# A change to a kernel

A Trainium2 kernel in Tile. Each change is traced through the code before it is run; then its result is given, and at the end why.

## The inputs

From the reference program:

~~~python
D_MODEL = 1024
BATCH = 1
SEQ = 256
DEPTH = 2
CTX_LEN = 256
GRID_W = 64
RMS_EPS = 1e-6
MLA_HEADS = 8
MLA_Q_LORA = 384
MLA_KV_LORA = 256
MLA_NOPE = 64
MLA_ROPE = 32
MLA_V = 64
MLA_QK = MLA_NOPE + MLA_ROPE
ROPE_PAIRS = MLA_ROPE // 4
ROPE_BASE = 10000.0
Q_BLOCK = 128
LRU_WIDTH = 512
LRU_BLOCKS = 8
LRU_BLOCK_DIM = LRU_WIDTH // LRU_BLOCKS
LRU_C = 8.0
LRU_CONV = 4
EVEN_SPLITS = (MLA_Q_LORA, MLA_Q_LORA + MLA_KV_LORA, MLA_Q_LORA + MLA_KV_LORA + MLA_ROPE, MLA_Q_LORA + MLA_KV_LORA + MLA_ROPE + LRU_WIDTH)
EVEN_IN = MLA_Q_LORA + MLA_KV_LORA + MLA_ROPE + 2 * LRU_WIDTH
EVEN_MIX = MLA_HEADS * MLA_V + LRU_WIDTH
HY_WIDTH = D_MODEL
HY_ORDER = 2
HY_CONV = 3
HY_BANDS = 16
HY_EMB = 2 * HY_BANDS + 1
HY_HIDDEN = 64
N_EXPERTS = 16
N_GROUPS = 4
EXPERTS_PER_GROUP = N_EXPERTS // N_GROUPS
TOP_K = 2
EXPERT_FF = 512
N_EVEN = (DEPTH + 1) // 2
N_ODD = DEPTH // 2
kernel_name = 'hybrid_mla_rglru_hyena_moe_dit'
~~~

The reference program's inputs, by name, type and shape:

~~~text
x: float32 [1, 256, 1024]
c: float32 [1, 1024]
ctx: float32 [1, 256, 1024]
c_ctx: float32 [1024]
ada_w: float32 [2, 1024, 6144]
ada_b: float32 [2, 6144]
norm1_g: float32 [2, 1024]
norm2_g: float32 [2, 1024]
final_g: float32 [1024]
ev_w_in: float32 [1, 1024, 1696]
mla_q_norm_g: float32 [1, 384]
mla_kv_norm_g: float32 [1, 256]
mla_w_uq: float32 [1, 384, 768]
mla_w_ukv: float32 [1, 256, 1024]
lru_conv_w: float32 [1, 4, 512]
lru_conv_b: float32 [1, 512]
lru_w_a: float32 [1, 2, 8, 64, 64]
lru_b_a: float32 [1, 2, 512]
lru_w_x: float32 [1, 2, 8, 64, 64]
lru_b_x: float32 [1, 2, 512]
lru_lambda: float32 [1, 2, 512]
ev_w_out: float32 [1, 1024, 1024]
od_w_in: float32 [1, 1024, 3072]
hy_conv_w: float32 [1, 3, 3072]
hy_conv_b: float32 [1, 3072]
hy_w1: float32 [1, 33, 64]
hy_b1: float32 [1, 64]
hy_freq1: float32 [1, 64]
hy_w2: float32 [1, 64, 64]
hy_b2: float32 [1, 64]
hy_freq2: float32 [1, 64]
hy_w3: float32 [1, 64, 4096]
hy_decay: float32 [1, 4, 1024]
hy_skip: float32 [1, 2, 1024]
od_w_out: float32 [1, 1024, 1024]
router_w: float32 [1024, 16]
router_b: float32 [16]
moe_w1: float32 [2, 16, 1024, 512]
moe_w3: float32 [2, 16, 1024, 512]
moe_w2: float32 [2, 16, 512, 1024]
~~~

## The kernel

This version passes the check below. Parts that the changes do not touch are left out, as marked.

~~~python
import math
from contextlib import ExitStack
import numpy as np
import concourse.bass as bass
import concourse.tile as tile
from concourse import mybir
F32 = mybir.dt.float32
I32 = mybir.dt.int32
F32R = mybir.dt.float32r
BF16 = mybir.dt.bfloat16
AF = mybir.ActivationFunctionType
OP = mybir.AluOpType
PSUM = bass.MemoryType.PSUM
D = 1024
KD = 8
NT = 256
# ... lines 17 to 19 left out
NW = 9
# ... lines 21 to 36 left out
ORDER = ("", "", "", "")
UXL = 1
RC = 0
XC = (1, 0, 1, 1)
BT3 = 0
FJ = ((0, 1, 1), (0, 1, 1), (1, 0, 1), (1, 2, 3), (0, 3, 3), (2, 0, 2), (2, 1, 1), (2, 4, 1))
E2 = 2
BGA = 0
SEQ = 'u0 u1 g0 u2 g1 r0 u3 b1 b3 b2 b1 g2 b1 k0 s0 k1 b1 g3 b1 k2 r2 k3 b4 s1 h0 b2 s2 n R V k4 s3 K k5 v0 m b3 b1 b2 Q b1 v1 b1 v2 b2 h1 b3 x0 e x1 v3'
ATT = (2, 2, 2, 2, 4, 3, 1, 2, 3, 5)
OUTB = (9, 0, 6, 8)
NORM = 'AD'
FILLS = 40
# ... lines 50 to 64 left out
PK, NPK = _layout([
    ("c", 8), ("cc", 8), ("n1", 16), ("n2", 16), ("qn", 3), ("kvn", 2), ("cw", 16), ("cb", 4),
    ("ba", 8), ("bx", 8), ("lam", 8), ("hw", 72), ("hb", 24), ("rb", 16), ("rw", 128), ("adab", 96),
    ("dec", 32), ("skip", 16), ("b1", 1), ("f1", 1), ("b2", 1), ("f2", 1), ("w1", 64), ("w2", 64)])
KC, NKC = _layout([
    ("ident", 128), ("tri", 128), ("selrow", 128), ("selc", 2), ("iota", CAP), ("lt", 16), ("cos", 32), ("sin", 32)])
def _pack_params(v):
# ... lines 72 to 100 left out
    cols("w2", np.asarray(v["hy_w2"])[0])
    return pk
def _shape_constants():
# ... lines 104 to 106 left out
    kc[:, KC["ident"]:KC["ident"] + 128] = np.eye(128)
# ... lines 108 to 128 left out
    for fn in (np.cos, np.sin):
        for par in range(2):
            dft.append(fn(th[par::2]))
    for fn in (np.cos, np.sin):
        for par in range(2):
            dft.append(fn(th[par::2]).T / 256.0)
    dft = np.ascontiguousarray(np.stack(dft, axis=1).reshape(128, 8 * 128).astype(f32))
    return kc, hc, dft
def build(tc, A, dbg=None, stop=None, cap=CAP):
    nc = tc.nc
    V, S, G, T = nc.vector, nc.scalar, nc.gpsimd, nc.tensor
# ... lines 140 to 142 left out
        if dbg is not None and name in dbg:
            nc.sync.dma_start(dbg[name], ap)
    kp = es.enter_context(tc.tile_pool(name="keep", bufs=1))
    wp = es.enter_context(tc.tile_pool(name="wring", bufs=NW))
    pp = es.enter_context(tc.tile_pool(name="psum", bufs=8, space=PSUM))
    hp = es.enter_context(tc.tile_pool(name="eights", bufs=1))
    cnt = [0]
    def nm(s):
        cnt[0] += 1
        return f"{s}_{cnt[0]}"
    def ps():
        return pp.tile([128, 512], F32, tag="ps", name=nm("ps"))
    def eight(n="sp", *shape, dt=F32):
        t = hp.tile([128, 2048], dt, tag="sp", name=nm(n), bufs=N8)
        if len(shape) == 2:
            t = t.rearrange("p (a b) -> p a b", a=shape[0])
        return t
    def ring(n, **dims):
        t = wp.tile([128, 2048], F32R, tag="w", name=nm(n))
# ... lines 162 to 164 left out
    def plan(key, src, shape):
        if key not in index:
            index[key] = len(order)
            order.append((key, src, shape))
    def emit(n):
        for _ in range(n):
            if emitted[0] < len(order):
# ... lines 172 to 174 left out
                t = apart[i]() if i in apart else wp.tile([128, 2048], F32, tag="w", name=nm("w"))
# ... lines 176 to 183 left out
    def mat(src, r0, nk, c0, nf):
        return src[r0:r0 + nk * 128, c0:c0 + nf].rearrange("(k p) f -> p k f", p=128)
    def plan_ada(l, s, halves=(0, 1)):
        for a in range(2 * halves[0], 2 * halves[-1] + 2):
            hf, kk = a % 2, a // 2
            plan(("ada", l, s, hf, kk), mat(A["ada_w"][l], kk * 512, 4, s * D + hf * 512, 512), (128, 4, 512))
    xp = []
    w_in = A["ev_w_in"][0]
    for hf in range(2):
        for s in range(2):
            for kk in range(2):
                plan(("ada", 0, s, hf, kk), mat(A["ada_w"][0], kk * 512, 4, s * D + hf * 512, 512), (128, 4, 512))
# ... lines 196 to 206 left out
    plan("ukv", mat(A["mla_w_ukv"][0], 0, 2, 0, 1024), (128, 2, 1024))
    plan_ada(0, 4)
    for kk, nk in ((0, 2), (2, 1)):
        plan(("uq", kk), mat(A["mla_w_uq"][0], kk * 128, nk, 0, 768), (128, nk, 768))
# ... lines 211 to 213 left out
    for k0 in range(0, 8, 2):
        plan(("wo", k0), mat(A["ev_w_out"][0], k0 * 128, 2, 0, 1024), (128, 2, 1024))
# ... lines 216 to 223 left out
    def moe_tiles(l):
        for j in range(8):
            for nme in ("w1", "w3"):
                for kk in range(2):
                    for e in (2 * j, 2 * j + 1):
                        yield ((nme, l, e, kk), mat(A["moe_" + nme][l, e], kk * 512, 4, 0, 512), (128, 4, 512))
            for h in range(2):
                for e in (2 * j, 2 * j + 1):
                    w2 = A["moe_w2"][l, e]
                    if j < 7:
                        yield (("w2", l, e, h), mat(w2, h * 256, 2, 0, 1024), (128, 2, 1024))
                    elif h == 0:
                        yield (("w2", l, e, 0), mat(w2, 0, 4, 0, 512), (128, 4, 512))
            if j == 7:
                for h in range(2):
                    for e in (14, 15):
                        yield (("w2", l, e, 1 + h), mat(A["moe_w2"][l, e], h * 256, 2, 512, 512), (128, 2, 512))
    plan_moe(0)
    for n in range(6):
        if n in EARLY:
            plan_moe(1, EARLY[n])
        for kk in range(2):
            plan(("odin", n, kk), mat(A["od_w_in"][0], kk * 512, 4, n * 512, 512), (128, 4, 512))
# ... lines 247 to 249 left out
    for k0 in range(0, 8, 2):
        plan(("odo", k0), mat(A["od_w_out"][0], k0 * 128, 2, 0, 1024), (128, 2, 1024))
    plan_moe(1)
    for i, t in enumerate(moe_tiles(1)):
        a = WHERE[i % len(WHERE)]
        if a != "w":
            apart[index[t[0]]] = eight if a == "e" else lambda: extra(NX[1])
    ctx = eight("ctx", 2, D)
    nc.sync.dma_start(ctx, A["ctx"][0].rearrange("(t p) d -> p t d", p=128))
    pk = kp.tile([128, NPK], F32, name="pk")
    nc.sync.dma_start(pk, A["pk"])
    fixed = eight("fixed")
    dft = fixed[:, 0:1024].rearrange("p (i k) -> p i k", i=8)
    hc, adab = fixed[:, 1024:1536], fixed[0:24, 1536:2048]
    nc.sync.dma_start(hc, A["hc"])
    kc = kp.tile([128, NKC], F32, name="kc")
    nc.sync.dma_start(kc, A["kc"])
    x = kp.tile([128, 2, D], F32, name="x")
    nc.sync.dma_start(x, A["x"][0].rearrange("(t p) d -> p t d", p=128))
    ident = kc[:, KC["ident"]:KC["ident"] + 128]
# ... lines 270 to 274 left out
    ones = kp.tile([128, 128], F32, name="ones")
    warm = kp.tile([128, 1], F32, name="warm")
    V.memset(ones, 1.0)
    def pc(name, i=0, n=1, rows=128):
        return pk[:rows, PK[name] + i:PK[name] + i + n]
    def copy(i, out, in_):
        if i % 2:
            V.tensor_copy(out, in_)
        else:
            S.activation(out, in_, AF.Copy)
# ... lines 285 to 288 left out
    S.activation(sg, cc, AF.Tanh, scale=0.5)
    V.scalar_tensor_tensor(sg, sg, 1.0, cc, op0=OP.add, op1=OP.mult)
    V.tensor_scalar(sg, sg, 0.5, None, op0=OP.mult)
# ... lines 292 to 295 left out
    def mc(l, kind):
        if (l, kind) not in MI:
            MI[l, kind] = len(MI)
        return modc[:, MI[l, kind], :]
    grow = {}
    def ada_columns(l, s, hf, use, e, lcol, n):
# ... lines 302 to 306 left out
        for i in range(n):
            kind = ("c" if i else "") + ("1" if s < 3 else "2")
            o = mc(l, use + kind)[:, hf * 4:hf * 4 + 4]
# ... lines 310 to 313 left out
    def ada_row(l, s, hf, e):
        if hf == 0:
            grow[l, s] = kp.tile([128, D], F32, tag="grow", name=nm("grow"), bufs=2)
        p2 = ps()
        T.matmul(p2, ones, e, start=True, stop=True)
        S.activation(grow[l, s][:, hf * 512:hf * 512 + 512], p2, AF.Copy)
    def ada_first(s, hf, alloc):
# ... lines 321 to 327 left out
        for i in range(2):
            copy(i, e[:, i * 256:i * 256 + 256], p[:, i * 256:i * 256 + 256])
        return e
    todo, ripe, current, ada_alloc, part = [], [], [], [None], [None]
    def later(l, s, use):
        todo.append((l, s, use))
    def ada_step():
        for r in ripe:
            r[0] += 1
        if ripe and ripe[0][0] > LAG:
            l, s, use, e = ripe.pop(0)[1]
            for hf in range(2):
                if use == "row":
                    ada_row(l, s, hf, e[:, hf, :])
                else:
                    ada_columns(l, s, hf, use, e[:, hf, :], ones, 1)
# ... lines 344 to 350 left out
        on = PLAN.get((l, s), "VP")
        for hf in range(2):
            eh = e[:, hf, :]
            if on[hf] == "P":
# ... lines 355 to 361 left out
                if k == 7:
                    S.activation(eh, part[0], AF.Copy)
# ... lines 364 to 368 left out
            elif k == 0:
                S.activation(eh, w[hf], AF.Copy, scale=c)
            else:
                t = ada_alloc[0]("et", 512)
                S.activation(t, w[hf], AF.Copy, scale=c)
                G.tensor_tensor(eh, eh, t, op=OP.add)
        current[1] += 1
        if current[1] == KD:
            if use == "row":
                for hf in range(2):
                    r = l * 12 + s * 2 + hf
                    V.scalar_tensor_tensor(e[0:24, hf, :], adab, ident[0:24, r:r + 1], e[0:24, hf, :], op0=OP.mult,
                                           op1=OP.add)
            ripe.append([0, (l, s, use, e)])
            current.clear()
        return True
    def bg(n=1):
        for _ in range(n):
# ... lines 387 to 397 left out
        V.tensor_scalar(b.bitcast(I32), a.bitcast(I32), 1, None, op0=OP.logical_shift_right)
# ... lines 399 to 411 left out
    def rms_rows(src, dst):
        ss = kp.tile([128, 2], F32, tag="ss2", name=nm("ss"), bufs=2)
        for t in range(2):
            S.activation(dst[:, t, :], src[:, t, :], AF.Square, accum_out=ss[:, t:t + 1])
        r = rstd_of(ss, 2, D)
# ... lines 417 to 440 left out
    ENG = {"P": mybir.EngineType.PE, "A": mybir.EngineType.Activation, "D": mybir.EngineType.DVE,
           "G": mybir.EngineType.Pool, "S": mybir.EngineType.SP}
    manual = []
    def in_order(engines=""):
        if manual:
            manual.pop().__exit__(None, None, None)
        if engines:
            manual.append(tc.manual_schedule(engines={ENG[e] for e in engines}))
            manual[0].__enter__()
    class router:
        def __init__(self, l, alloc):
            self.l, self.alloc = l, alloc
            self.sc, self.sh, self.r, self.xT, self.p = mc(l, "sc2"), mc(l, "sh2"), {}, {}, {}
# ... lines 454 to 458 left out
        def weigh(self):
            rw = pc("rw", 0, 128).rearrange("p (k e) -> p k e", k=KD)
            self.rw = kp.tile([128, KD, 16], F32, tag="rws", name=nm("rws"))
            V.tensor_tensor(self.rw, rw, self.sc[:, :, None].to_broadcast([128, KD, 16]), op=OP.mult)
            p = ps()
            for k in range(KD):
                T.matmul(p[:, :16], self.sh[:, k:k + 1].to_broadcast([128, 128]), rw[:, k, :], start=(k == 0),
                         stop=(k == KD - 1))
            self.bias = kp.tile([128, 16], F32, tag="rwb", name=nm("rwb"))
            S.activation(self.bias, p[:, :16], AF.Copy)
        def enter(self, i):
            t, n = divmod(i, 2)
            p = ps()
            for k in range(4):
                T.transpose(p[:, k * 128:k * 128 + 128], x[:, t, (4 * n + k) * 128:(4 * n + k) * 128 + 128], ident)
            S.activation(self.alloc().bitcast(BF16)[:, :512], x[:, t, n * 512:n * 512 + 512], AF.Square,
                         accum_out=self.ss[:, i:i + 1])
            self.xT[i] = self.alloc()
            S.activation(self.xT[i], p, AF.Copy)
# ... lines 478 to 484 left out
        def norm(self, t):
            V.tensor_tensor(self.ss[:, 2 * t:2 * t + 1], self.ss[:, 2 * t:2 * t + 1], self.ss[:, 2 * t + 1:2 * t + 2],
                            op=OP.add)
            self.r[t] = rstd_of(self.ss[:, 2 * t:2 * t + 1], 1, D)
        def logits(self, t):
            V.scalar_tensor_tensor(self.logit[:, t, :], self.p[t][:, :16], self.r[t], self.bias, op0=OP.mult,
                                   op1=OP.add)
        def run(self, out):
            self.weigh()
            next(out)
            for i in range(4):
                if i == 2:
                    self.norm(0)
# ... lines 498 to 504 left out
            self.norm(1)
            self.weights(3)
            self.logits(1)
            self.y = [eight(n, 2, D, dt=F32R) for n in ("yh", "yl")]
# ... lines 509 to 512 left out
            elif CH == 1:
                self.split(0)
                in_order("A")
                self.choose()
                self.split(1)
                in_order()
            elif CH == 2:
                self.split(0)
                in_order("AD")
                self.choose()
                self.split(1)
                in_order()
            elif CH == 3:
                in_order("A")
# ... lines 527 to 529 left out
                in_order()
        def split(self, t):
            yh, yl = self.y
            for n in range(2):
                c = slice(n * 512, n * 512 + 512)
                S.activation(yh[:, t, c], x[:, t, c], AF.Copy, scale=self.r[t])
                v = self.alloc()
                S.activation(v, x[:, t, c], AF.Copy, scale=self.r[t])
                G.tensor_tensor(yl[:, t, c], v, yh[:, t, c].bitcast(F32), op=OP.subtract)
        def rank(self, v, n, out):
            gt, eq = (self.cmp[:, i, :n].rearrange("p g (i j) -> p g i j", i=4) for i in range(2))
            vi = v[:, :, :, None].to_broadcast([128, n, 4, 4])
            vj = v[:, :, None, :].to_broadcast([128, n, 4, 4])
# ... lines 543 to 545 left out
            V.tensor_tensor(eqf, eqf, lt[:, None, :].to_broadcast([128, n, 16]), op=OP.mult)
            V.tensor_tensor(gtf, gtf, eqf, op=OP.add)
            V.tensor_reduce(out, gt, axis=mybir.AxisListType.X, op=OP.add)
        def choose(self):
# ... lines 550 to 552 left out
            S.activation(s, self.logit, AF.Tanh, scale=0.5)
            V.tensor_scalar(s, s, 0.5, 0.5, op0=OP.mult, op1=OP.add)
            V.tensor_tensor(sel, s, pc("rb", 0, 16)[:, None, :].to_broadcast([128, 2, 16]), op=OP.add)
# ... lines 556 to 562 left out
            V.tensor_tensor(grp(msk), grp(msk), gr[:, :, None].to_broadcast([128, 8, 4]), op=OP.mult)
        def count(self):
# ... lines 565 to 567 left out
            T.matmul(p[:, 16:32], ones, msk[:, 0, :], start=True, stop=False)
            T.matmul(p[:, 16:32], tri, msk[:, 1, :], start=False, stop=True)
            q = self.q = ps()
            for t in range(2):
                T.matmul(q[0:1, 0:16], ones[:, 0:1], msk[:, t, :], start=(t == 0), stop=(t == 1))
# ... lines 573 to 583 left out
        def gates(self):
# ... lines 585 to 588 left out
            V.reciprocal(sm[:, 3, 0:2], sm[:, 2, 0:2])
            V.tensor_tensor(gate, gate, sm[:, 3, 0:2, None].to_broadcast([128, 2, 16]), op=OP.mult)
    ndec = kp.tile([128, 32], F32, name="ndec")
    a2 = kp.tile([128, NT], F32, name="a2T")
    def sine(out, p, f, b, rows, alloc):
        t = alloc("sin", 512)
        a, k = t[0:rows, 0:NT], t[0:rows, NT:]
        V.tensor_scalar(a, p, b, f, op0=OP.add, op1=OP.mult)
# ... lines 597 to 602 left out
    def taps_input(alloc):
# ... lines 604 to 611 left out
        for i in range(2):
            T.matmul(p[64 * i:64 * i + 64, 0:NT], pc("w2", 0, 64, 64), a1[0:64], start=True, stop=True,
# ... lines 614 to 617 left out
    in_order(ORDER[0])
    with ExitStack() as pa:
# ... lines 620 to 623 left out
        hT = [eight("hT", 4, 512) for _ in range(2)]
        lw = eight("lw").rearrange("p (g d c j) -> p g d c j", g=2, d=2, c=4)
        y = eight("y", 2, D)
        ctxn = eight("ctxn", 2, D)
        G.memset(lw, 0.0)
        get(("wux", 1))
        nc.sync.dma_start(adab, A["ada_b"].rearrange("l (r f) -> (l r) f", f=512))
        for g, nme in enumerate(("lru_w_a", "lru_w_x")):
            for b in range(2):
                nc.sync.dma_start(
                    lw[64 * b:64 * b + 64, g, :, :, 64 * b:64 * b + 64],
                    A[nme][0].rearrange("d (c b) i j -> b i d c j", b=2)[b])
# ... lines 636 to 639 left out
        for i, (src, dst) in enumerate(((ctx, ctxn), (x, y))):
            for k2 in range(4):
                p = ps()
                for k in (2 * k2, 2 * k2 + 1):
                    for t in range(2):
                        m = k % 2 * 256 + t * 128
                        T.transpose(p[:, m:m + 128], dst[:, t, k * 128:k * 128 + 128], ident)
                copy(k2, hT[k2 // 2][:, k2 % 2 * 2:k2 % 2 * 2 + 2, i * 256:i * 256 + 256], p.rearrange("p (k t) -> p k t", k=2))
# ... lines 648 to 661 left out
        S.activation(sv, ab, AF.Exp, scale=-1.0)
        V.tensor_scalar(q0, sv, 2.0, None, op0=OP.add)
        V.reciprocal(ab, q0)
        V.tensor_tensor(sv, sv, ab, op=OP.mult)
        V.tensor_tensor(s2, sv, sv, op=OP.mult)
# ... lines 667 to 669 left out
        V.scalar_tensor_tensor(q0, q0, 1.0, sv, op0=OP.add, op1=OP.mult)
        V.tensor_scalar(ab, lam, 0.0, -1.0, op0=OP.min, op1=OP.mult)
        V.scalar_tensor_tensor(hk, q0, 2.0, ab, op0=OP.mult, op1=OP.add)
        V.tensor_scalar(nhk, hk, -4.0, None, op0=OP.mult)
        V.tensor_scalar(hk, hk, 4.0, None, op0=OP.mult)
# ... lines 675 to 677 left out
        def ux_sum(b, hf):
            if hf == 0:
                uxp[b] = ps()
            for k in range(4 * hf, 4 * hf + 4):
                T.matmul(uxp[b], get(("wux", hf))[:, k % 4, b * 128:b * 128 + 128], hT[hf][:, k % 4, :], start=(k == 0),
                         stop=(k == KD - 1))
        for hf in range(2):
            e = []
            for s in range(2):
# ... lines 687 to 690 left out
                e.append(ada_first(s, hf, t4))
# ... lines 692 to 695 left out
            for k in range(4 * hf, 4 * hf + 4):
                for i, (o, kd) in enumerate(((0, "c1"), (256, "1"))):
                    v = hT[hf][:, k % 4, o:o + NT]
                    m, a = mc(0, "sc" + kd)[:, k:k + 1], mc(0, "sh" + kd)[:, k:k + 1]
                    if (2 * k + i) % 3:
                        V.tensor_scalar(v, v, m, a, op0=OP.mult, op1=OP.add)
                    else:
                        S.activation(v, v, AF.Identity, scale=m, bias=a)
        V.memset(cs[:, :, 1], 0.0)
        u = eight("u").rearrange("p (b s t) -> p b s t", b=4, s=2)
        ug = eight("ug", 2, D)[:, 0, :].rearrange("p (b t) -> p b t", b=4)
# ... lines 707 to 709 left out
        def ux(b):
# ... lines 711 to 714 left out
            S.activation(u[:, b], pv, AF.Identity, scale=pc("cw", 8 + b), bias=pc("cb", b))
            for j, d in ((1, -1), (0, -2), (3, 1)):
                o = slice(-d, NT) if d < 0 else slice(0, NT - d)
                i = slice(0, NT + d) if d < 0 else slice(d, NT)
                V.scalar_tensor_tensor(u[:, b, :, o], pv[:, :, i], pc("cw", 4 * j + b), u[:, b, :, o],
                                       op0=OP.mult, op1=OP.add)
        def gates(b):
# ... lines 722 to 726 left out
            for d in range(2):
# ... lines 728 to 730 left out
                S.activation(r[:, d, :], p, AF.Tanh, scale=0.5, bias=hba[:, i:i + 1])
                p = ps()
                T.matmul(p, lw[:, 1, d, b, :], ub, start=True, stop=True)
                S.activation(g[:, d, :], p, AF.Tanh, scale=0.5, bias=hbx[:, i:i + 1])
            for d in range(2):
                i = d * 4 + b
                S.activation(th[:, d, :], r[:, d, :], AF.Tanh, scale=hk[:, i:i + 1], bias=hk[:, i:i + 1])
                S.activation(r[:, d, :], r[:, d, :], AF.Exp, scale=nhk[:, i:i + 1], bias=nhk[:, i:i + 1])
            if str(b) in SQ:
                G.tensor_tensor(a2, r, r, op=OP.mult)
            else:
                S.activation(a2, r, AF.Square)
            V.scalar_tensor_tensor(g, g, 1.0, ub[:, None, :].to_broadcast([128, 2, 512]), op0=OP.add, op1=OP.mult)
            V.scalar_tensor_tensor(a2, a2, 1.0, th, op0=OP.add, op1=OP.mult)
            lru[b] = (r, g, th, a2)
        def roots(b):
            a2 = lru["a2"].rearrange("p b d t -> p (b d t)")
            S.activation(a2, a2, AF.Sqrt, scale=0.25)
# ... lines 749 to 751 left out
        def scans(b):
            r, g, h, _ = lru[b]
# ... lines 754 to 761 left out
        def latent(i):
            p = ps()
            w, n, m, t = ("wkv", 288, 256, i) if i < 4 else ("wq", 384, 384, i - 2)
            for k in range(KD):
                T.matmul(p[:, :n], hT[k // 4][:, k % 4, t * 128:t * 128 + 128], get((w, k // 4))[:, k % 4, :],
                         start=(k == 0), stop=(k == KD - 1))
            junk = t4("junk", 384)
            S.activation(junk[:, :m], p[:, :m], AF.Square, accum_out=ss[:, i:i + 1])
            lat[i] = p
        kr = ap.tile([128, 4, 32], F32, name="kr")
        def norm_kv():
            rkv = rstd_of(ss[:, 0:4], 4, 256)
            o = t4("ckvn", 4, 256)
            for t in range(4):
                V.tensor_scalar(o[:, t, :], lat[t][:, :256], rkv[:, t:t + 1], None, op0=OP.mult)
                S.activation(kr[:, t, :], lat[t][:, 256:288], AF.Copy)
# ... lines 778 to 784 left out
        def by_features(src, nt, nch, gain):
            o = t4("cT", nch, nt * 128)
            for c in range(nch):
                p = ps()
                for t in range(nt):
                    T.transpose(p[:, t * 128:t * 128 + 128], src[:, t, c * 128:c * 128 + 128], ident)
                V.tensor_scalar(o[:, c, :], p[:, :nt * 128], pc(gain, c), None, op0=OP.mult)
            return o
        def gate_branch(b2):
            p = ps()
            for b in (2 * b2, 2 * b2 + 1):
                for k in range(KD):
                    T.matmul(p[:, (b % 2) * 256:(b % 2) * 256 + 256],
                             get(("wug", k // 4))[:, k % 4, b * 128:b * 128 + 128],
                             hT[k // 4][:, k % 4, 256:512], start=(k == 0), stop=(k == KD - 1))
            S.activation(ug[:, 2 * b2:2 * b2 + 2, :], p, AF.Copy)
        def gelu():
            S.activation(gl, ug, AF.Square)
            V.tensor_scalar(gl, gl, 0.044715, 1.0, op0=OP.mult, op1=OP.add)
            V.tensor_tensor(gl, gl, ug, op=OP.mult)
            S.activation(gl, gl, AF.Tanh, scale=math.sqrt(2.0 / math.pi))
        tcos = kc[:, KC["cos"]:KC["cos"] + 32].rearrange("p (t a f) -> p t a f", t=2, a=2)
        tsin = kc[:, KC["sin"]:KC["sin"] + 32].rearrange("p (t a f) -> p t a f", t=2, a=2)
        def rotate(v, t, n):
            rt = t4("rt", 4, NH, 16)
            v = v.rearrange("p n (a s f) -> p n a s f", a=2, s=2)
            cb = tcos[:, t, None].to_broadcast([128, n, 2, 8])
            sb = tsin[:, t, None].to_broadcast([128, n, 2, 8])
# ... lines 813 to 821 left out
        def keys_values(t):
            k_ = km[t] = t4("km", NH, 96)
            ukv = get("ukv")
            for n in range(2):
# ... lines 826 to 830 left out
                copy(0, k_[:, 4 * n:4 * n + 4, 0:64], pv[:, :, 0:64])
                copy(n, act["vt"][:, t, 4 * n:4 * n + 4, :], pv[:, :, 64:128])
            V.tensor_copy(k_[:, :, 64:96], kr[:, t, None, :].to_broadcast([128, NH, 32]))
        qm = {}
        def queries(t):
            q = qm[t] = t4("qm", NH, 96)
            for n in range(2):
# ... lines 838 to 842 left out
                copy(n, q[:, 4 * n:4 * n + 4, :], p[:, :384].rearrange("p (h f) -> p h f", h=4))
            rotate(q[:, :, 64:96], t, NH)
        def key_features(h):
            p = ps()
            for t in range(4):
                T.transpose(p[0:96, t * 128:t * 128 + 128], km[t][:, h, :], ident)
            copy(h, kT[h // 4][0:96, h % 4, :], p[0:96, :])
        def query_features(h2):
            p = ps()
            for h in (2 * h2, 2 * h2 + 1):
                for t in range(2):
                    o = (h % 2) * 256 + t * 128
                    T.transpose(p[0:96, o:o + 128], qm[t][:, h, :], ident)
            copy(h2, qT[0:96, 2 * h2:2 * h2 + 2, :], p[0:96, :].rearrange("p (h t) -> p h t", h=2))
# ... lines 857 to 868 left out
        def values():
            act["vt"] = eight("vt").rearrange("p (t h f) -> p t h f", t=4, h=NH)
# ... lines 871 to 875 left out
        kT = [eight("kT", 4, 512) for _ in range(2)]
        qT = eight("qT", NH, NT)
# ... lines 878 to 881 left out
        V.scalar_tensor_tensor(gl, gl, 1.0, ug, op0=OP.add, op1=OP.mult)
        mixT = eight("mix", KD, NT)
# ... lines 884 to 888 left out
        def scores(h):
            pm[h] = t4("pm", 2, 512)
            for t in range(2):
# ... lines 892 to 895 left out
                S.activation(pm[h][:, t, :], p, AF.Exp, scale=QSCALE, bias=nmx[:, h, t:t + 1],
                             accum_out=den[:, t, h:h + 1])
        def turn(h):
            pt[h] = t4("pt", 4, NT)
            for k2 in range(2):
                p = ps()
                for kt in (2 * k2, 2 * k2 + 1):
                    for t in range(2):
                        o = (kt % 2) * 256 + t * 128
                        T.transpose(p[:, o:o + 128], pm[h][:, t, kt * 128:kt * 128 + 128], ident)
                copy(k2, pt[h][:, 2 * k2:2 * k2 + 2, :], p.rearrange("p (k t) -> p k t", k=2))
        mixed_ = {}
        def mix_values(c):
            p = ps()
            for i in range(2):
                h = 2 * c + i
                V.reciprocal(rden[:, :, h], den[:, :, h])
# ... lines 913 to 918 left out
            V.tensor_tensor(o, p[:, :NT].rearrange("p (t h f) -> p t h f", t=2, h=2),
                            rden[:, :, 2 * c:2 * c + 2, None].to_broadcast([128, 2, 2, 64]), op=OP.mult)
        def mix_features(c):
            p = ps()
            for t in range(2):
                T.transpose(p[:, t * 128:t * 128 + 128], mixed_[c][:, t].rearrange("p h f -> p (h f)"), ident)
            S.activation(mixT[:, c, :], p[:, :NT], AF.Copy)
        for h, n in enumerate(ATT):
            if h < NH:
                scores(h)
            if h >= 2 and h % 2:
                mix_values(h // 2 - 1)
            if h >= 4 and h % 2 == 0:
                mix_features(h // 2 - 2)
            if 1 <= h <= NH:
                turn(h - 1)
            bg(n)
        mix_features(3)
        out = project_out([mixT], lambda k: [get(("wo", k // 2 * 2))[:, k % 2, :]], lambda: grow[0, 2],
                          lambda n: t4(n, 512), (4, 5, 6, 7, 0, 1, 2, 3))
        for n in OUTB:
            next(out)
            bg(n)
        if BGA == 0:
            bg_all()
        route0 = router(0, lambda: t4("xT", 512))
        route0.run(out)
        bg_all()
        dump("x1", x)
    def extra(nx):
        return xp[-1].tile([128, 2048], F32, tag="x", name=nm("x"), bufs=nx)
    n = NW + N8 - 3 + NX[0]
    for i in range(84):
        if i < 5 or n <= i < n + E2:
            apart[index["w1", 0, 0, 0] + i] = eight
        elif 5 <= i % n < 5 + NX[0]:
            apart[index["w1", 0, 0, 0] + i] = lambda: extra(NX[0])
    emit(5)
    w0 = ExitStack()
# ... lines 958 to 964 stand in the diff
        in_order(ORDER[1 + 2 * l])
        steps = filler(wk, f2) if filler else iter(())
        next(steps, None)
        sc, sh, gate, (yh, yl) = route.sc, route.sh, route.gate, route.y
        left = [budget]
        def fill(n=1):
            for _ in range(min(n, left[0])):
                left[0] -= 1
                next(steps, None)
        def w2(n, dt=F32):
            return wk.tile([128, 512], dt, tag="t2", name=nm(n), bufs=WT2[l])
        place_, xe, st, gs, hid, act, po, ye, yeh = {}, {}, {}, {}, {}, {}, {}, {}, {}
        def place(d, pos):
            P = place_[d] = wk.tile([128, 2, 4, CAP], F32R, tag="P", name=nm("P"))
            for t in range(2):
                V.tensor_tensor(P[:, t], iota[:, None, :].to_broadcast([128, 4, CAP]),
                                pos[:, t, 4 * d:4 * d + 4, None].to_broadcast([128, 4, CAP]), op=OP.is_equal)
                if cap < CAP:
                    V.memset(P[:, t, :, cap:].bitcast(F32), 0.0)
        def gather(d):
            P = place_[d]
            e = xe[d] = wk.tile([128, KD, 256], F32, tag="xe", name=nm("xe"))
            for k2 in range(4):
                p = ps()
                for kk in range(2):
                    k = 2 * k2 + kk
                    for i in range(4):
                        t = i // 2
                        T.matmul(p[:, kk * 256:kk * 256 + 256], (yl if i % 2 else yh)[:, t, k * 128:k * 128 + 128],
                                 P[:, t].rearrange("p e s -> p (e s)"), start=(i == 0), stop=(i == 3))
                k = 2 * k2
                V.tensor_scalar(e[:, k, :], p[:, :256], sc[:, k:k + 1], sh[:, k:k + 1], op0=OP.mult, op1=OP.add)
                k += 1
                S.activation(e[:, k, :], p[:, 256:], AF.Identity, scale=sc[:, k:k + 1], bias=sh[:, k:k + 1])
        def slots(j):
# ... lines 1000 to 1003 left out
            for t in range(2):
                T.transpose(p[:, t * 128:t * 128 + 128], Pj[t], ident)
            for t in range(2):
                T.matmul(p[:, 256:258], Pj[t], gate[:, t, 2 * j:2 * j + 2], start=(t == 0), stop=(t == 1))
            S.activation(s, p[:, :NT], AF.Copy)
# ... lines 1009 to 1017 left out
        def silu(j):
            th = act[j] = w2("th")
            a = S.activation(th, hid[j, "w1"], AF.Tanh, scale=0.5)
# ... lines 1021 to 1024 left out
        def turn(j):
            p = ps()
            for k in range(4):
                T.transpose(p[:, k * 128:k * 128 + 128], act[j][:, k * 128:k * 128 + 128], ident)
            at = act[j] = w2("at")
            for i in range(2):
                copy(i, at[:, 256 * i:256 * i + 256], p[:, 256 * i:256 * i + 256])
        def down(j, n, weight, ks=range(4)):
            if 0 in ks:
                po[j, n] = ps()
            p = po[j, n]
            for k in ks:
                for i in range(2):
                    o = k * 128 + 64 * i
                    T.matmul(p[64 * i:64 * i + 64, :], act[j][:, o:o + 64],
                             weight("w2", 2 * j + i, k, n), start=(k == 0), stop=(k == 3),
                             tile_position=(0, 64 * i))
        def weigh(j, n):
            e = w2("ye")
            V.scalar_tensor_tensor(e, po[j, n], gs[j], grow[l, 5][:, n * 512:n * 512 + 512], op0=OP.mult, op1=OP.mult)
            h = w2("yeh", F32R)
            S.activation(h, e, AF.Copy)
            o = w2("yel", F32R)
            V.tensor_tensor(o, e, h.bitcast(F32), op=OP.subtract)
            ye[j, n] = (h, o)
        def back(j, t, ns=(0, 1)):
            for n in ns:
                p = ps()
                for i in range(2):
                    T.matmul(p, st[j][:, t * 128:t * 128 + 128], ye[j, n][i], start=(i == 0), stop=(i == 1))
                xs = x[:, t, n * 512:n * 512 + 512]
                V.tensor_tensor(xs, xs, p, op=OP.add)
# ... lines 1057 to 1070 stand in the diff
            nk = 2 if nme == "w2" else 4
            return get((nme, l, e, k // nk))[:, k % nk, n * 512:n * 512 + 512]
        def again(nme, e, k, n=0):
            t = wk.tile([128, 512], F32, tag="t2", name=nm("wr"), bufs=WT2[l])
            nc.sync.dma_start(t, A["moe_" + nme][l, e, k * 128:k * 128 + 128, n * 512:n * 512 + 512])
            return t
        route.count()
        place(0, route.pos)
        route.rounds()
        gather(0)
        route.gates()
        n_reg = nc.values_load(route.nr[0:1, 0:1], min_val=1, max_val=rounds,
                               skip_runtime_bounds_check_because="one plus a count of true comparisons")
        for j in range(8):
            up(j, "w1", first)
            a = silu(j)
            if j == 7:
                with tc.issue_after(a.ins):
                    S.activation(warm, ones[:, 0:1], AF.Sqrt)
            if j == 0:
                slots(0)
                slots(1)
            else:
                back(j - 1, 0)
                back(j - 1, 1)
            fill(fills[j][0])
            up(j, "w3", first)
            times(j)
            if j % 2 and j < 7:
                place(j // 2 + 1, route.pos)
                gather(j // 2 + 1)
                slots(j + 1)
                slots(j + 2)
                fill(fills[j][1] - 1)
            else:
                fill(fills[j][1])
            turn(j)
            fill(fills[j][2])
            down(j, 0, first)
            weigh(j, 0)
            if j == 7:
                fill(99)
                down(j, 1, first, (0, 1))
                back(j, 0, (0,))
                back(j, 1, (0,))
                if late:
                    late(0)
                squares(0)
                down(j, 1, first, (2, 3))
            else:
                down(j, 1, first)
            weigh(j, 1)
        back(7, 0, (1,))
# ... lines 1124 to 1133 stand in the diff
                V.tensor_scalar(posr, posr, -float(cap), None, op0=OP.add)
                for d in range(4):
                    place(d, posr)
                    gather(d)
                    for j in (2 * d, 2 * d + 1):
                        slots(j)
                        up(j, "w1", again)
                        up(j, "w3", again)
                        silu(j)
                        times(j)
                        turn(j)
                        for n in range(2):
                            down(j, n, again)
                            weigh(j, n)
                            for t in range(2):
                                back(j, t, (n,))
            for n in range(2):
# ... lines 1151 to 1160 stand in the diff
        def load(o, hf):
            w = w3[o, hf] = wk.tile([128, 512], F32, tag="w3", name=nm("w3"), bufs=2)
            for i in range(2):
                c = (2 * o + i) * D + hf * 512
                nc.scalar.dma_start(w[64 * i:64 * i + 64], A["hy_w3"][0][:, c:c + 512])
        def project(o, hf, b):
            p = raw[o, hf, b] = [ps(), ps()]
            e = ex[o, hf, b] = t2("e")
            for i in range(2):
                T.matmul(p[i][:, :NT], w3[o, hf][64 * i:64 * i + 64, b * 128:b * 128 + 128], a2[64 * i:64 * i + 64],
                         start=True, stop=True, tile_position=(64 * i, 0))
                j = (2 * o + i) * 8 + hf * 4 + b
                S.activation(e[:, i * NT:i * NT + NT], hc[:, 0:NT], AF.Exp, scale=ndec[:, j:j + 1])
        def normalize(o, hf, b):
            e, p, c = ex[o, hf, b], raw[o, hf, b], hf * 4 + b
            for i in range(2):
                V.tensor_tensor(e[:, i * NT:i * NT + NT], e[:, i * NT:i * NT + NT], p[i][:, :NT], op=OP.mult)
            l1 = wk.tile([128, 2], F32, tag="l1", name=nm("l1"), bufs=2)
            V.tensor_reduce(l1[:, 0:1], e, axis=mybir.AxisListType.X, op=OP.add, apply_absolute_value=True)
            V.tensor_scalar(l1[:, 0:1], l1[:, 0:1], 1e-6, None, op0=OP.add)
            V.reciprocal(l1[:, 1:2], l1[:, 0:1])
            V.tensor_scalar(e, e, l1[:, 1:2], None, op0=OP.mult)
            q = sums[o, hf, b] = t2("q").rearrange("p (i t) -> p i t", i=2)
            G.tensor_tensor(q[:, 1], e[:, :NT], e[:, NT:], op=OP.subtract)
            V.tensor_tensor(q[:, 0], e[:, :NT], e[:, NT:], op=OP.add)
            V.tensor_tensor(q[:, 0, 0:1], q[:, 0, 0:1], pc("skip", o * 8 + c), op=OP.add)
        def taps(o, hf, b):
            q = sums[o, hf, b]
            p = ps()
            for i in range(2):
                for par in range(2):
                    m = (2 * i + par) * 128
                    T.transpose(p[:, m:m + 128], q[:, i, par::2], ident)
            if b == 0:
                spec[o, hf] = eight("spec", 4, 512)
            S.activation(spec[o, hf][:, :, b * 128:b * 128 + 128].rearrange("p (r s) c -> p r s c", r=2),
                         p.rearrange("p (s r c) -> p r s c", s=2, r=2), AF.Copy)
# ... lines 1198 to 1200 left out
        for i in range(len(todo) + 2):
# ... lines 1202 to 1210 left out
            if i >= 2 and i % 4 == 1:
                o, hf = todo[i - 2][:2]
                s = [spec[o, hf][:, m, :] for m in range(4)]
                yield from butterflies([s[0], s[2], s[1], s[3]], s, t2, late=i == len(todo) + 1)
    def butterflies(src, dst, t2, late=False):
        pq = {}
        for i in (0, 2):
            p, q = pq[i] = ps(), ps()
            T.matmul(q, dft[:, i + 1, :], src[i + 1], start=True, stop=True)
            T.matmul(p, dft[:, i, :], src[i], start=True, stop=True)
            if late:
                yield
            else:
                yield from shares(pq, i, dst, t2)
        if late:
            for i in (0, 2):
                yield from shares(pq, i, dst, t2)
    def shares(pq, i, dst, t2):
        p, q = pq[i]
        qs = t2("qs")
        S.activation(qs, q, AF.Copy)
        V.tensor_tensor(dst[i // 2], p, qs, op=OP.add)
        if i == 0:
            V.tensor_tensor(dst[2], p, qs, op=OP.subtract)
        else:
            V.tensor_tensor(dst[3], qs, p, op=OP.subtract)
        yield
    with w0 as ws:
        xt = []
        def turned(n):
            if not xt:
                xt.append(eight("xt", KD, NT))
            for k2 in range(2 * n, 2 * n + 2):
                p = ps()
                for i in range(2):
                    for t in range(2):
# ... lines 1247 to 1276 stand in the diff
        hk_ = ph.enter_context(tc.tile_pool(name="hyena", bufs=1, reuse_waits="tile"))
        def t2(n, *shape):
            return hk_.tile([128, 512], F32, tag="t2", name=nm(n), bufs=HT2)
        def te(n, *shape):
            return hk_.tile([128] + list(shape), F32, tag=n, name=nm(n), bufs=EB) if n == "e" else t2(n)
        ada_alloc[0] = te
        v, x1 = y, eight("x1", 2, D)
        x2 = hk_.tile([128, KD, NT], F32, name="x2")
        us, work, prod = {}, [], {}
        def do(n=1):
            for _ in range(n):
                while work and next(work[0], True):
                    work.pop(0)
        def project(n, **hooks):
            hf = n % 2
            pp_ = [ps(), ps()]
            for g in range(4):
                w = get(("odin", n, g // 2))
                for b in range(4):
                    pb = pp_[b // 2][:, (b % 2) * NT:(b % 2) * NT + NT]
                    for k in (2 * g, 2 * g + 1):
                        T.matmul(pb, w[:, k % 4, b * 128:b * 128 + 128], hT[:, k, :],
                                 start=(k == 0 and b % 2 == 0), stop=(k == KD - 1 and b % 2 == 1))
                do(2)
                bg(BGP[n])
                if f"g{g}" in hooks:
                    hooks[f"g{g}"]()
            us[n] = []
            for b2 in range(2):
                u2 = t2("u").rearrange("p (b t) -> p b t", b=2) if n < 4 else x2[:, hf * 4 + 2 * b2:hf * 4 + 2 * b2 + 2, :]
                us[n].append(u2)
                for b in (2 * b2, 2 * b2 + 1):
# ... lines 1309 to 1311 left out
                    S.activation(u, pb, AF.Identity, scale=pc("hw", 24 + c), bias=pc("hb", c))
# ... lines 1313 to 1315 left out
        def by_tokens(n):
            hf = n % 2
            for par in range(2):
                p = ps()
                for b in range(4):
                    T.transpose(p[:, b * 128:b * 128 + 128], us[n][b // 2][:, b % 2, par::2], ident)
                copy(0, (v if n < 2 else x1)[:, par, hf * 512:hf * 512 + 512], p)
        def conv_fwd(o, hf):
            cols = slice(hf * 512, hf * 512 + 512)
            f = [t2("f") for _ in range(4)]
            z = x1 if o else v
            for _ in butterflies([z[:, i % 2, cols] for i in range(4)], f, t2):
                pass
            work.append(products(o, hf, f))
        def products(o, hf, f):
# ... lines 1331 to 1334 left out
            tb = [(t2("t"), t2("b")) for _ in sets]
            for step in range(3):
                for (E, c, s, hcos, hsin), (t, b) in zip(sets, tb):
# ... lines 1338 to 1343 left out
                    else:
                        E.tensor_tensor(c, c, t, op=OP.subtract)
                        E.tensor_tensor(b, b, s, op=OP.add)
                        out.append((c, b, s, t))
                yield
            (c1, b1, s1, t1), (c0, b0, s0, t0) = out
            V.tensor_tensor(s0, c0, c1, op=OP.add)
            V.tensor_tensor(t0, b0, b1, op=OP.subtract)
            yield
            V.tensor_tensor(s1, c0, c1, op=OP.subtract)
            V.tensor_tensor(t1, b0, b1, op=OP.add)
            prod[o, hf] = ((s0, t0), (s1, t1))
        def inv_tokens(hf):
# ... lines 1357 to 1359 left out
            cols = slice(hf * 512, hf * 512 + 512)
# ... lines 1361 to 1365 left out
        def inv_features(hf):
# ... lines 1367 to 1369 left out
            for b2 in range(2):
# ... lines 1371 to 1373 left out
                        m = (b % 2) * NT + par * 128
                        for i in range(2):
                            T.matmul(p[:, m:m + 128], sp[par][i][:, b * 128:b * 128 + 128], dft[:, 4 + 2 * i + par, :],
                                     start=(i == 0), stop=(i == 1))
                c = slice(hf * 4 + 2 * b2, hf * 4 + 2 * b2 + 2)
                xv = x2[:, c, :].rearrange("p b (t two) -> p b two t", two=2)
                V.tensor_tensor(xv, xv, p.rearrange("p (b two t) -> p b two t", b=2, two=2), op=OP.mult)
        project(0)
        project(1, g1=lambda: by_tokens(0))
        conv_fwd(0, 0)
        project(2, g1=lambda: by_tokens(1))
        conv_fwd(0, 1)
        project(3, g1=lambda: by_tokens(2))
        inv_tokens(0)
        if BT3 < 0:
            by_tokens(3)
        conv_fwd(1, 0)
        if BT3 < 0:
            project(4)
        else:
            project(4, **{f"g{BT3}": lambda: by_tokens(3)})
        inv_tokens(1)
        project(5, g1=lambda: conv_fwd(1, 1), g3=lambda: inv_features(0))
        out = project_out([x2], lambda k: [get(("odo", k // 2 * 2))[:, k % 2, :]], lambda: grow[1, 2], t2,
                          tuple(range(8)))
        for k in range(4):
            if k == 3:
                inv_features(1)
            next(out)
            bg(2)
# ... lines 1404 to 1410 stand in the diff
    dump("x3", x)
# ... lines 1412 to 1428 stand in the diff
        "ev_w_out", "od_w_in", "hy_w3", "od_w_out", "moe_w1", "moe_w3", "moe_w2")
def arrays_of(inputs):
    v = {k: np.asarray(a) for k, a in inputs.items()}
    out = {"in_pk": _pack_params(v)}
    for name, a in zip(("kc", "hc", "dft"), _shape_constants()):
        out["in_" + name] = a
    for name in _BIG:
        out["in_" + name] = np.ascontiguousarray(v[name])
    return out
def kernel(**inputs):
    import concourse.bacc as bacc
    from concourse.bass_utils import run_bass_kernel_spmd
    nc = bacc.Bacc("TRN2", target_bir_lowering=False, num_devices=1)
    arrays = arrays_of(inputs)
    aps = {n[3:]: nc.dram_tensor(n, a.shape, mybir.dt.from_np(a.dtype), kind="ExternalInput").ap()
           for n, a in arrays.items()}
    aps["out"] = nc.dram_tensor("out_0_dram", (1, NT, D), F32, kind="ExternalOutput").ap()
    with tile.TileContext(nc, schedule_with_timeline_sim=True) as tc:
        build(tc, aps)
    r = run_bass_kernel_spmd(nc, [arrays], core_ids=[0])
    return r.results[0]["out_0_dram"]
~~~

## The check

Each version is built for the chip and then run in the instruction-level simulator with its race detector on. The run must end, and the outputs must be finite and agree with the reference within bounds. A version can fail by a data race, a semaphore race, a deadlock, NaN or inf, wrong values, a read of memory that it has not written, or a refusal by the build. The simulator fills memory that was never written with NaN and refuses most reads of bytes that still belong to an earlier tile. Tile gives a tile its slot at its first write; tiles of one tag take their slots in the order in which the code first writes them, while other ready work may be reordered; a deadlock over slots is found when the kernel is built.

## Change 1, to the kernel above

~~~diff
--- before.py
+++ after.py
@@ -958,7 +958,7 @@
     if NX[0]:
         xp.append(w0.enter_context(tc.tile_pool(name="extra0", bufs=1, reuse_waits="tile")))
     emit(n - 5)
-    def moe(l, route, ws, filler=None, fills=((0, 0, 0),) * 8, budget=0, late=None):
+    def moe(l, route, ws, prepare, finish, filler=None, fills=((0, 0, 0),) * 8, budget=0, late=None):
         wk = ws.enter_context(tc.tile_pool(name=f"moe{l}", bufs=1, reuse_waits="tile"))
         def f2(n):
             return wk.tile([128, 512], F32, tag="f2", name=nm(n), bufs=FT2)
@@ -1057,14 +1057,14 @@
         nrm = kp.tile([128, 3, 2], F32, tag="nrm", name=nm("nrm"))
         def squares(n):
             for t in range(2):
-                sq = S.activation(w2("sq"), x[:, t, n * 512:n * 512 + 512], AF.Square, accum_out=nrm[:, n, t:t + 1])
+                S.activation(w2("sq"), x[:, t, n * 512:n * 512 + 512], AF.Square, accum_out=nrm[:, n, t:t + 1])
             if n == 0:
                 V.tensor_scalar(nrm[:, 0], nrm[:, 0], 1.0 / D, EPS, op0=OP.mult, op1=OP.add)
-            else:
-                for t in range(2):
-                    S.activation(nrm[:, 2, t:t + 1], nrm[:, 1, t:t + 1], AF.Sqrt, scale=1.0 / D, bias=nrm[:, 0, t:t + 1])
-                V.reciprocal(nrm[:, 2], nrm[:, 2])
-            return sq.ins
+        def norm():
+            for t in range(2):
+                S.activation(nrm[:, 2, t:t + 1], nrm[:, 1, t:t + 1], AF.Sqrt, scale=1.0 / D, bias=nrm[:, 0, t:t + 1])
+            V.reciprocal(nrm[:, 2], nrm[:, 2])
+            return nrm[:, 2]
         def first(nme, e, k, n=0):
             if nme == "w2" and e >= 14:
                 return get((nme, l, e, 1 + k // 2))[:, k % 2, :] if n else get((nme, l, e, 0))[:, k, :]
@@ -1124,10 +1124,14 @@
         back(7, 1, (1,))
         if late:
             late(1)
-        behind = squares(1)
+        squares(1)
         emit(NW - 4 - (emitted[0] - used[0]))
         in_order()
-        with tc.If(n_reg > 1):
+        if prepare:
+            prepare()
+        with tc.If(n_reg < 2) as one:
+            finish(norm)
+        with one.Else():
             posr = route.tmp
             V.tensor_copy(posr, route.pos)
             with tc.For_i(1, n_reg) as _:
@@ -1151,10 +1155,10 @@
                 if late:
                     late(n)
                 squares(n)
+            finish(norm)
         in_order(ORDER[2] if l == 0 else ORDER[3])
         for _ in steps:
             pass
-        return nrm[:, 2], behind
     def filters(wk, t2):
         nc.scalar.dma_start(dft, A["dft"].rearrange("p (i k) -> p i k", i=8))
         w3, ex, raw, sums = {}, {}, {}, {}
@@ -1247,30 +1251,32 @@
                         o, c = i * NT + t * 128, (2 * k2 + i) * 128
                         T.transpose(p[:, o:o + 128], x[:, t, c:c + 128], ident)
                 copy(XC[k2], xt[0][:, 2 * k2:2 * k2 + 2, :], p.rearrange("p (k t) -> p k t", k=2))
-        r, behind = moe(0, route0, ws, filters, FJ, FILLS, turned)
+        def prepare():
+            made_[:] = [eight("v", 2, D)]
+        def modulated(norm):
+            dg = made_[0].rearrange("p a (b t) -> p (a b) t", t=NT)
+            sc1, sh1 = mc(1, "sc1"), mc(1, "sh1")
+            r = norm()
+            p = ps()
+            for t in range(2):
+                o = slice(t * 128, t * 128 + 128)
+                V.tensor_scalar(dg[:, 0, o], ident, r[:, t:t + 1], None, op0=OP.mult)
+                T.matmul(p[:, o], ones, dg[:, 0, o], start=True, stop=True)
+            rows = dg[:, 1, :]
+            copy(RC, rows, p[:, :NT])
+            for k2 in range(4):
+                f = xt[0][:, 2 * k2:2 * k2 + 2, :]
+                V.tensor_tensor(f, f, rows[:, None, :].to_broadcast([128, 2, NT]), op=OP.mult)
+                for i in range(2):
+                    k = 2 * k2 + i
+                    if i == 0 and k2:
+                        V.tensor_scalar(f[:, i], f[:, i], sc1[:, k:k + 1], sh1[:, k:k + 1], op0=OP.mult, op1=OP.add)
+                    else:
+                        S.activation(f[:, i], f[:, i], AF.Identity, scale=sc1[:, k:k + 1], bias=sh1[:, k:k + 1])
+        made_ = []
+        moe(0, route0, ws, prepare, modulated, filters, FJ, FILLS, turned)
         dump("x2", x)
-        hT = xt[0]
-        y = eight("v", 2, D)
-        in_order(NORM)
-        dg = y.rearrange("p a (b t) -> p (a b) t", t=NT)
-        p = ps()
-        for t in range(2):
-            o = slice(t * 128, t * 128 + 128)
-            V.tensor_scalar(dg[:, 0, o], ident, r[:, t:t + 1], None, op0=OP.mult)
-            T.matmul(p[:, o], ones, dg[:, 0, o], start=True, stop=True)
-        rows = dg[:, 1, :]
-        copy(RC, rows, p[:, :NT])
-        sc1, sh1 = mc(1, "sc1"), mc(1, "sh1")
-        for k2 in range(4):
-            f = hT[:, 2 * k2:2 * k2 + 2, :]
-            V.tensor_tensor(f, f, rows[:, None, :].to_broadcast([128, 2, NT]), op=OP.mult)
-            for i in range(2):
-                k = 2 * k2 + i
-                if i == 0 and k2:
-                    V.tensor_scalar(f[:, i], f[:, i], sc1[:, k:k + 1], sh1[:, k:k + 1], op0=OP.mult, op1=OP.add)
-                else:
-                    S.activation(f[:, i], f[:, i], AF.Identity, scale=sc1[:, k:k + 1], bias=sh1[:, k:k + 1])
-        in_order(ORDER[2])
+        hT, y = xt[0], made_[0]
     later(1, 2, "row")
     later(1, 5, "row")
     with ExitStack() as ph:
@@ -1404,7 +1410,7 @@
             do(2)
         dump("z2", x2)
         bg_all()
-        S.activation(warm, r[:, 0:1], AF.Tanh)
+        S.activation(warm, ones[:, 0:1], AF.Tanh)
         emit(WHERE.index("x") - sum(EARLY.values()))
         route1 = router(1, lambda: t2("xT"))
         route1.run(out)
@@ -1412,17 +1418,21 @@
     xp.append(es.enter_context(tc.tile_pool(name="extra", bufs=1, reuse_waits="tile")))
     emit(len(WHERE) - WHERE.index("x"))
     with ExitStack() as ws:
-        r, _ = moe(1, route1, ws)
-        fg = wp.tile([128, 2048], F32, tag="w", name="fg")[:, :D]
-        nc.sync.dma_start(fg, A["final_g"][None, :].to_broadcast([128, D]))
-        for t, n in ((1, 1), (0, 0), (0, 1), (1, 0)):
-            c = slice(n * 512, n * 512 + 512)
-            if t and n:
-                S.activation(x[:, t, c], x[:, t, c], AF.Copy, scale=r[:, t:t + 1])
-                G.tensor_tensor(x[:, t, c], x[:, t, c], fg[:, c], op=OP.mult)
-            else:
-                V.scalar_tensor_tensor(x[:, t, c], x[:, t, c], r[:, t:t + 1], fg[:, c], op0=OP.mult, op1=OP.mult)
-            (nc.scalar if n else nc.sync).dma_start(A["out"][0, t * 128:t * 128 + 128, c], x[:, t, c])
+        fg = []
+        def final_gain():
+            fg.append(wp.tile([128, 2048], F32, tag="w", name="fg")[:, :D])
+            nc.sync.dma_start(fg[0], A["final_g"][None, :].to_broadcast([128, D]))
+        def final(norm):
+            c0, c1 = slice(0, 512), slice(512, 1024)
+            for t in range(2):
+                V.tensor_tensor(x[:, t, c0], x[:, t, c0], fg[0][:, c0], op=OP.mult)
+            r = norm()
+            for t in range(2):
+                S.activation(x[:, t, c0], x[:, t, c0], AF.Copy, scale=r[:, t:t + 1])
+                nc.scalar.dma_start(A["out"][0, t * 128:t * 128 + 128, c0], x[:, t, c0])
+                V.scalar_tensor_tensor(x[:, t, c1], x[:, t, c1], r[:, t:t + 1], fg[0][:, c1], op0=OP.mult, op1=OP.mult)
+                nc.sync.dma_start(A["out"][0, t * 128:t * 128 + 128, c1], x[:, t, c1])
+        moe(1, route1, ws, final_gain, final)
     in_order()
     es.close()
 _BIG = ("x", "ctx", "ada_w", "ada_b", "final_g", "ev_w_in", "mla_w_uq", "mla_w_ukv", "lru_w_a", "lru_w_x",
~~~

### Trace

1. Hunks in the diff's order.
 - `moe` takes `prepare` and `finish`.
 - `squares` no longer returns an instruction. The square root and reciprocal over `nrm[:, 2]` move to `norm()`.
 - The block `tc.If(n_reg > 1)` becomes `tc.If(n_reg < 2) as one`, holding `finish(norm)`, then `one.Else()`, holding the extra rounds and a second `finish(norm)`. `prepare()` runs before both.
 - The modulation after layer 0's `moe` (tag "sp" tile "v", one PSUM tile, `xt[0]`) moves into `modulated`, traced once per branch.
 - The `warm` Tanh reads `ones` instead of `r`.
 - Layer 1's `fg` load moves into `final_gain`. The output arithmetic and the four output DMAs move into `final`.

2. `norm()`. Are its inputs written first? `squares(0)` runs in the j == 7 trip and turns `nrm[:, 0]` into sum/D + EPS. `squares(1)` runs just before the If and fills `nrm[:, 1]`. The result is sqrt(s1/D + s0/D + EPS), inverted by `V.reciprocal(nrm[:, 2], nrm[:, 2])`. In the Else, both halves are recomputed from the final x by `squares(n)` for n = 0, 1 before `finish(norm)`. Values agree on both paths.

3. Condition. `n_reg` has min 1. With 1, the first branch runs once; with 2 or more, the Else runs `For_i(1, n_reg)`. The cases are complementary, and `one.Else()` follows its If directly.

4. In-place work on `xt[0]`. Could it be scaled twice? Only one branch executes. In the Else, `late(n)` calls `turned`, which rewrites all of `xt[0]` from the new x (k2 = 0, 1 for n = 0; 2, 3 for n = 1) before `modulated` scales it. No double scaling.

5. Operands in `modulated`. `V.tensor_scalar(dg[:, 0, o], ident, r[:, t:t + 1], ...)` has SBUF operands. `T.matmul(p[:, o], ones, dg[:, 0, o], start=True, stop=True)` writes columns 0..127, then 128..255, of one bank. The second start clears the bits but not the data, as the Trainium skill's PSUM page states, and nothing accumulates afterwards. `copy(RC, rows, p[:, :NT])` with RC = 0 is a ScalarE copy out of PSUM. All of these are legal.

6. Layer 1. `final_gain` writes `fg[0]` by DMA before the If, in tag "w". Every moe weight has been read by `first` by then, and `again` uses tag "t2", so a ring slot can be released by earlier code. In `final`, x's first half is multiplied by the gain before `r = norm()`, but `norm` reads only `nrm`, so the norm is unaffected. Each half is then scaled by r once and stored.

7. Layer 0's counterpart is different: `made_[:] = [eight("v", 2, D)]` only calls `tile()`. The slot is given at the first write, which is `V.tensor_scalar(dg[:, 0, o], ...)` inside the first branch. Is an "sp" slot free there?

8. The number of slots. N8 is in a left-out line, but the printed plan fixes it. `n = NW + N8 - 3 + NX[0]` is the length of one cycle of weight tiles. Of its first n tiles, `i < 5` go to `eight`, `5 <= i % n < 5 + NX[0]` go to `extra`, and the rest go to the NW ring. For the ring to hold the remaining NW, N8 - 3 = 5, so N8 = 8. The 3 reserved are `fixed`, `yh` and `yl`, and `emit(5)` fills the other five.

9. Tiles of tag "sp" that are live at the end of layer 0's main part:
 - `fixed` (1): `dft` is read by `butterflies` and by `inv_features` later.
 - `yh`, `yl` (2): created by `self.y = [eight(n, 2, D, dt=F32R) ...]` in the router.
 - `spec[o, hf]` for o, hf in {0, 1} (4): kept for the Hyena products.
 - `xt[0]` (1): written by `late(0)` and read as `hT` in the Hyena phase.
 The total is 8 of 8. The weight tiles that used `eight` (five, then E2 = 2) were read by `first` and are gone.

10. Are all four `spec` tiles written by then? Fill counts from FJ, with the minus one at odd j below 7, are 2, 1, 2, 5, 6, 4, 4, 7, which make 31. `fill(99)` then takes the last 9 of the budget of 40. `filters` has 18 outer trips, and its fourth `spec` starts at about the fifteenth. The yields in lines 1202 to 1210 are left out. The printed `butterflies` yields are 2, 2, 2 for the first three groups and 4 for the last, so even two yields per outer trip put the fourth spec near step 36. Were one still unwritten, its first write would come in `for _ in steps: pass` after the block, and one slot would be spare. The count favours all four being allocated.

11. Who can free a slot for "v"? `fixed`, `spec` and `xt[0]` are read after the If. Only `yh` and `yl` end before the Hyena phase, and their last reads are in the Else: `gather(d)` inside `for d in range(4)`, through `(yl if i % 2 else yh)[:, t, k * 128:k * 128 + 128]`. A release depends on all accessors, the Else's gathers included. The first write of "v" stands in the If, ahead of that Else. Each conditional block is scheduled as one unit and the Else must directly follow, so the gathers cannot be moved ahead. The write of "v" needs the release of `yh` or `yl`; that release needs the Else; the Else follows the If that contains the write. This is a cycle.

12. Why the earlier order closed it: `y = eight("v", 2, D)` was first written after the whole conditional, when `yh` and `yl` had been released. "v" and the later `x1` took exactly those two slots. Moving only the `tile()` call ahead in `prepare` does not alter when the slot is wanted.

13. Other places. PSUM tiles in the branches rotate among eight, and earlier matmul outputs have been read by then. `S.activation(warm, ones[:, 0:1], AF.Tanh)` reads a tile set by `V.memset(ones, 1.0)`. The removed `in_order(NORM)` carried an ordering, not a data wait; Tile tracks the data.

14. Weighing. Values, bounds and operands hold. The one serious fault is the slot cycle over tag "sp" in layer 0: eight live tiles and a ninth first written before the last readers of the only releasable pair. It would show while the kernel is built, before any simulation. The remaining doubt is N8, inferred from the weight plan rather than read, and the fourth `spec`. The forecast is a deadlock over slots.

Verdict before the run: it deadlocks (chance of passing: 13 in 100).

### Result

The version deadlocked.

~~~text
DeadlockException: Deadlock detected!
Tile w_1377_5558 (needed by I-5559, InstDMACopy from kernel.py::177) is waiting for a slot of tag 'w' of pool 'wring' (bufs=9); all of that tag's slots are held by w_1352_5441, w_1353_5443, w_1361_5496, w_1376_5556, w_745_3427, w_746_3429, w_747_3431, w_748_3433, w_749_3435.
Tile v_750_3437 (needed by I-3438, BassTileConditionalBlock from kernel.py::1132) is waiting for a slot of tag 'sp' of pool 'eights' (bufs=8); all of that tag's slots are held by fixed_2_71, spec_408_2092, spec_510_2508, spec_571_2740, spec_665_3119, xt_729_3371, yh_316_1648, yl_317_1649.
If the tiles on a line above must be live at the same time, raise bufs= for their tag or give some of them another tag.
  line 1456, in kernel: with tile.TileContext(nc, schedule_with_timeline_sim=True) as tc:
~~~

## Trying a fix

Step 11 found it: `v_750_3437` waits at I-3438 while `fixed`, four `spec`, `xt`, `yh`, `yl` hold all eight "sp" slots. The diagonal and `rows` together need only 512 columns, so scratch from `w2` suffices in each branch; "v" can wait until Hyena. The "w" line follows from the stall.

~~~diff
--- before.py
+++ after.py
@@ -1131,5 +1131,5 @@
             prepare()
         with tc.If(n_reg < 2) as one:
-            finish(norm)
+            finish(norm, w2)
         with one.Else():
             posr = route.tmp
@@ -1156,5 +1156,5 @@
                     late(n)
                 squares(n)
-            finish(norm)
+            finish(norm, w2)
         in_order(ORDER[2] if l == 0 else ORDER[3])
         for _ in steps:
@@ -1252,8 +1252,6 @@
                         T.transpose(p[:, o:o + 128], x[:, t, c:c + 128], ident)
                 copy(XC[k2], xt[0][:, 2 * k2:2 * k2 + 2, :], p.rearrange("p (k t) -> p k t", k=2))
-        def prepare():
-            made_[:] = [eight("v", 2, D)]
-        def modulated(norm):
-            dg = made_[0].rearrange("p a (b t) -> p (a b) t", t=NT)
+        def modulated(norm, alloc):
+            dg = alloc("dg").rearrange("p (b t) -> p b t", t=NT)
             sc1, sh1 = mc(1, "sc1"), mc(1, "sh1")
             r = norm()
@@ -1274,8 +1272,7 @@
                     else:
                         S.activation(f[:, i], f[:, i], AF.Identity, scale=sc1[:, k:k + 1], bias=sh1[:, k:k + 1])
-        made_ = []
-        moe(0, route0, ws, prepare, modulated, filters, FJ, FILLS, turned)
+        moe(0, route0, ws, None, modulated, filters, FJ, FILLS, turned)
         dump("x2", x)
-        hT, y = xt[0], made_[0]
+        hT, y = xt[0], eight("v", 2, D)
     later(1, 2, "row")
     later(1, 5, "row")
@@ -1423,5 +1420,5 @@
             fg.append(wp.tile([128, 2048], F32, tag="w", name="fg")[:, :D])
             nc.sync.dma_start(fg[0], A["final_g"][None, :].to_broadcast([128, D]))
-        def final(norm):
+        def final(norm, alloc):
             c0, c1 = slice(0, 512), slice(512, 1024)
             for t in range(2):
~~~

No "sp" tile is first written inside the conditional now. "v" is first written by `by_tokens(0)`, after both branches, and takes a slot of `yh` or `yl`; `x1` takes the other. The "t2" tiles before the block are all read by earlier code, and the scratch dies in its branch. The SBUF total is unchanged. Risks are a left-out weight emission taking an "sp" slot before "v", and faults of the two-branch block that the deadlock hid. Chance of passing: 80 in 100.

The patched version passed the check.

The run confirms that the "sp" cycle is gone and that the branch scratch fits "t2"; the patched version was not run on a chip. This cures the fault and keeps the two-branch form, giving up only layer 0's `prepare`. The forecast says that the earlier "t2" tiles "are all read by earlier code"; `w2("sq")` is only written. That the "w" line follows from the stall is likely: the message shows no such link.

## Why change 1 failed

The rule is Tile's: a slot is given at first write, a release follows every accessor, and a conditional is scheduled as a unit. A tile first written in the If therefore cannot use a slot that a tile live before the conditional holds and whose last readers stand in its Else.

Before the change, the first write of `dg` stood after `moe` had returned, behind both the conditional and the last gathers.

On a chip. The build stops while the instructions are being ordered, so no program exists and nothing reaches a chip.

The trace in hindsight. Step 11 decided it, and step 9's list of live tiles holds.

Step 8 inferred N8 from the weight plan; bufs=8 settles it. Step 10's 18 outer trips and the place of the fourth `spec` rested on left-out lines; the four `spec` holders settle that doubt. The trace did not foresee the waiting "w" tile. On step 13, the patched version passes without `in_order(NORM)`, so the check does not need that ordering.

To carry over. When code that first writes a pooled tile moves into one branch of a conditional, count the tag's live tiles and check that a slot is free before the conditional or is released by readers ahead of it; for a first write in the If, readers in its Else of a tile live before the conditional come too late. An early `tile()` call does not reserve the slot.
